# A change to a kernel

A Trainium2 kernel in raw Bass for eight cores. Each change is traced through the code before it is run; then its result is given, and at the end why.

## The inputs

From the reference program:

~~~python
D_MODEL = 1024
BATCH = 4
SEQ = 4096
DEPTH = 2
FOURIER_GROUPS = 4
FOURIER_GROUP_DIM = D_MODEL // 8
FOURIER_WIDTH = FOURIER_GROUPS * FOURIER_GROUP_DIM
DIFF_HEADS = 4
DIFF_QK_DIM = D_MODEL // 16
DIFF_V_DIM = 2 * DIFF_QK_DIM
DIFF_WIDTH = DIFF_HEADS * DIFF_V_DIM
DIFF_QK_WIDTH = DIFF_HEADS * 2 * DIFF_QK_DIM
EVEN_IN_WIDTH = FOURIER_WIDTH + 2 * DIFF_QK_WIDTH + DIFF_WIDTH
EVEN_MIX_WIDTH = FOURIER_WIDTH + DIFF_WIDTH
Q_BLOCK = 128
REL_BUCKETS = 32
REL_MAX_DIST = 128
SGU_CHUNK = 128
SGU_GROUPS = 8
SGU_WIDTH = D_MODEL
SGU_GROUP_DIM = SGU_WIDTH // SGU_GROUPS
D_FF = ((-(-8 * D_MODEL // 3) + 255) // 256) * 256
RMS_EPS = 1e-6
N_EVEN = (DEPTH + 1) // 2
N_ODD = DEPTH // 2
kernel_name = 'hybrid_fourier_diffattn_sgu_encoder'
def setup_inputs(seed: int = 0) -> dict:
    key = jax.random.key(seed)
    ks = jax.random.split(key, 20)
    f32 = jnp.float32
    nrm = lambda k, shape, scale: jax.random.normal(k, shape, f32) * scale
    gain = lambda k, shape: 1.0 + 0.02 * jax.random.normal(k, shape, f32)
    return {
        'x': jax.random.normal(ks[0], (BATCH, SEQ, D_MODEL), f32),
        'rel_bias_table': nrm(ks[1], (REL_BUCKETS, DIFF_HEADS), 0.5),
        'norm_mix_g': gain(ks[2], (DEPTH, D_MODEL)),
        'norm_ffn_g': gain(ks[3], (DEPTH, D_MODEL)),
        'even_w_in': nrm(ks[4], (N_EVEN, D_MODEL, EVEN_IN_WIDTH), D_MODEL ** -0.5),
        'even_w_out': nrm(ks[5], (N_EVEN, EVEN_MIX_WIDTH, D_MODEL), EVEN_MIX_WIDTH ** -0.5),
        'diff_lambda': nrm(ks[6], (N_EVEN, 4, DIFF_QK_DIM), 0.1),
        'diff_subln_g': gain(ks[7], (N_EVEN, DIFF_V_DIM)),
        'odd_w_uv': nrm(ks[8], (N_ODD, D_MODEL, 2 * SGU_WIDTH), D_MODEL ** -0.5),
        'odd_v_norm_g': gain(ks[9], (N_ODD, SGU_WIDTH)),
        'odd_w_s': nrm(ks[10], (N_ODD, SGU_GROUPS, SGU_CHUNK, SGU_CHUNK), SGU_CHUNK ** -0.5),
        'odd_b_s': gain(ks[11], (N_ODD, SGU_GROUPS, SGU_CHUNK)),
        'odd_w_out': nrm(ks[12], (N_ODD, SGU_WIDTH, D_MODEL), SGU_WIDTH ** -0.5),
        'ffn_w1': nrm(ks[13], (DEPTH, D_MODEL, D_FF), D_MODEL ** -0.5),
        'ffn_w3': nrm(ks[14], (DEPTH, D_MODEL, D_FF), D_MODEL ** -0.5),
        'ffn_w2': nrm(ks[15], (DEPTH, D_FF, D_MODEL), D_FF ** -0.5),
        'final_norm_g': gain(ks[16], (D_MODEL,)),
    }
~~~

## The kernel

This version passes the check below. Parts that the changes do not touch are left out, as marked.

~~~python
import math
import numpy as np
import ml_dtypes
from contextlib import ExitStack
import concourse.bass as bass
import concourse.mybir as mybir
from concourse.bass_utils import run_bass_kernel_spmd
F32 = mybir.dt.float32
BF16 = mybir.dt.bfloat16
I32 = mybir.dt.int32
AF = mybir.ActivationFunctionType
ALU = mybir.AluOpType
D = 1024
S = 4096
NB = 4
DFF = 2816
NJ = DFF // 128
NP = NJ // 2
EPS = 1e-6
LAM_INIT0 = 0.8 - 0.6 * math.exp(-0.3 * 0)
class Count:
# ... lines 22 to 26 left out
    def up(self, *key):
        self.n += 1
        self.book[(self.name,) + key] = self.n
        return self.sem, 1
    def up16(self, *key):
        self.n += 16
        self.book[(self.name,) + key] = self.n
        return self.sem, 16
    def has(self, *key):
        return (self.name,) + key in self.book
    def at(self, *key):
        if self.book["counted"]:
            return self.sem, self.book[(self.name,) + key]
        return self.sem, self.book.get((self.name,) + key, 1)
    def now(self):
        return self.sem, self.n
# ... lines 43 to 46 left out
    def wait_ge(self, sem, n):
        if self.height.get(id(sem), 0) < n:
            self.height[id(sem)] = n
            self.eng.wait_ge(sem, n)
class Banks:
# ... lines 52 to 61 left out
    def take_two(self, *key):
        self.n += self.n % 2
        b, old0 = self.take(*key)
        _, old1 = self.take(*key)
# ... lines 66 to 71 left out
OSL = (slice(0, 2048, 4), slice(2, 2048, 4), slice(1, 1024, 2), slice(1025, 2048, 2))
# ... lines 73 to 76 left out
            1: [(3 + i, 9 + 4 * i) for i in range(6)],
            2: [(7 + i, 9 + 4 * i) for i in range(6)],
            3: [(16, 5), (11, 9), (12, 13), (13, 17), (14, 21), (31, 25), (15, 29)]}
# ... lines 80 to 86 stand in the diff
    return 16 * (t // 2) + PAIRS[g][t % 2]
def key_order(qc):
    near_at = {p: kt for kt, p in NEAR_POS[qc]}
# ... lines 90 to 110 left out
def side_plan():
    queue = []
    for c in range(4):
        queue += [("dft", c, fi) for fi in range(4)] + ([("skip", 1)] if c < 3 else [])
# ... lines 115 to 117 left out
    count = {"dft": 8, "q2": 8, "k2": 8, "v2": 16, "k3": 8, "q3": 8, "op0": 4, "op1": 4, "at": 4, "nt": 8}
# ... lines 119 to 124 left out
    rows = []
# ... lines 126 to 158 left out
    return rows, [("at", 3, 3)] + queue + [("op1", t, p) for t in range(12, 16) for p in range(3)]
# ... lines 160 to 165 left out
def build_pass(nc, book):
    def din(name, shape, dt=F32):
        return nc.dram_tensor(name, list(shape), dt, kind="ExternalInput").ap()
    x = din("x", [S, D])
    w_in_d = din("w_in", [D, 2048])
    w_out0_d = din("w_out0", [D, D])
    w_uv_d = din("w_uv", [D, 2048])
    w_out1_d = din("w_out1", [D, D])
    w1_d = [din("w1_%d" % l, [D, DFF]) for l in range(2)]
    w3_d = [din("w3_%d" % l, [D, DFF]) for l in range(2)]
    w2_d = [din("w2_%d" % l, [DFF, D]) for l in range(2)]
# ... lines 177 to 181 left out
    dft_d = din("dft", [4, 2, 1024, 512], BF16)
    cheb_d = din("cheb", [128, 128], BF16)
    jrev_d = din("jrev", [128, 128], BF16)
    wown_d = din("wown", [128, 4, 1152])
    woth_d = din("woth", [128, 4, 3, 512])
# ... lines 187 to 192 stand in the diff
    es = ExitStack()
    with es:
        arena = es.enter_context(nc.sbuf_tensor("arena", [128, 431 * 256], BF16))
        psum = es.enter_context(nc.psum_tensor("psum", [128, 4096], F32))
        def count(name):
            return Count(nc, es, name, book)
        def view(off_kib, shape, dt):
            esz = 2 if dt == BF16 else 4
            n = 1
            for s_ in shape[1:]:
                n *= s_
            o = int(off_kib * 512)
            a = arena[:, o:o + n * esz // 2]
            if dt == F32:
                a = a.bitcast(F32)
            if len(shape) == 3:
                a = a.rearrange("p (a b) -> p a b", a=shape[1])
            elif len(shape) == 4:
                a = a.rearrange("p (a b c) -> p a b c", a=shape[1], b=shape[2])
            return a
# ... lines 213 to 223 left out
        wside_in = {nm: count("w%s_in" % nm) for nm in ("k2", "q2", "k3", "q3", "v23", "oa")}
        wfs_in = [count("wfs%d_in" % i) for i in range(4)]
        eb_in = count("eb_in")
# ... lines 227 to 232 stand in the diff
        wuv_in = [count("wuv%d_in" % cb) for cb in range(4)]
        wo1_in = count("wo1_in")
        gate_in = [count("wsT_in"), count("bsb_in"), count("gvT_in")]
# ... lines 236 to 245 left out
        grp = count("matmul_group")
        ev_act = count("bank_emptied_act")
        ev_dve = count("bank_emptied_dve")
        lam_exp = count("lam_exp")
        logits = count("logits")
# ... lines 251 to 257 left out
        side = count("side_item")
# ... lines 259 to 262 left out
        gate_sum = count("gate_sum")
        gate_mul = count("gate_mul")
        snap = count("partial_copied")
# ... lines 266 to 272 stand in the diff
                return None
            if key[0] in ("Y0", "Y1", "Z0", "Z1"):
                return block_sum.at("11" if key[0][0] == "Y" else "12", int(key[0][1]), *key[1:])
            if key[0] == "W1":
                return gated.at("21", *key[1:])
            return ev_act.at(*key) if ev_act.has(*key) else ev_dve.at(*key)
# ... lines 279 to 324 left out
        wv23 = view(189, [128, 8, 256], BF16)
# ... lines 326 to 328 left out
        w_oa = view(72, [128, 4, 1024], BF16)
# ... lines 330 to 339 left out
        hn2 = [view(o_, [128, 1024], BF16) for o_ in (108, 110)]
        hnT_ = view(84, [128, 8, 1024], BF16)
        T1, T2, T4 = (view(o_, [128, 4, 512], BF16) for o_ in (100, 104, 108))
        B11, B12 = hnT_[:, 0:4, 0:512], hnT_[:, 0:4, 512:1024]
        B21, B22 = hnT_[:, 4:8, 0:512], hnT_[:, 4:8, 512:1024]
# ... lines 345 to 353 stand in the diff
        w_uv = {0: view(179, [128, 8, 512], BF16), 2: view(133, [128, 8, 512], BF16), 3: view(189, [128, 8, 512], BF16)}
        w_o1 = [view(64 + 2 * kk, [128, 1024], BF16) for kk in range(8)]
        uT = view(112, [128, 8, 1024], BF16)
        yT = view(147, [128, 8, 1024], BF16)
        vn = [view(163 + 2 * i, [128, 1024], BF16) for i in range(8)]
        wsTf = view(141, [128, 8, 128], F32)
        wsr = [view(o_, [128, 8, 128], BF16) for o_ in (145, 211)]
        bsb = view(80, [128, 8, 128], F32)
        svt = view(207, [128, 8, 128], F32)
        gfin = view(141, [128, 1024], F32)
        ot = [view(o_, [128, 1024], F32) for o_ in (133, 137, 189, 193)]
        oh = [view(207 + 2 * i, [128, 512], F32) for i in range(2)]
        Lq = [psum[:, 0:1024], psum[:, 1024:2048]]
        own4 = hnT.rearrange("p k (f t c) -> p k f t c", f=2, t=16)
        banks = Banks(book)
        def raw_of(a):
            return (a - 8) % 3 if a >= 8 else (2 if a == 1 else 3)
# ... lines 371 to 374 left out
        def tensor():
# ... lines 376 to 378 left out
            def enter(*key):
                b, old = banks.take(*key)
                if old is not None and old[0] != "warm":
                    pe.wait_ge(*emptied(old))
                return b
            def warm_up(n):
# ... lines 385 to 388 left out
                for _ in range(n):
                    mm(bank(b, 256), lhsT=ident, rhs=warm, start=True, stop=True)
            def turn(n):
                b = enter("tr", n)
                pe.wait_ge(*normed.at("in", n))
                for kk in range(8):
                    i = nc.tensor.transpose(out=bank_bf(b)[:, kk * 128:(kk + 1) * 128], in_=hn[n % 3][:, kk * 128:(kk + 1) * 128], identity=ident)
# ... lines 396 to 447 left out
            def fold(a):
# ... lines 449 to 562 left out
            def side_work(item, lo, hi, n, b):
# ... lines 564 to 587 left out
                for m in range(lo, hi):
# ... lines 589 to 601 left out
                    elif kind == "v2":
                        t, kk = m // 8, m % 8
# ... lines 604 to 645 left out
            def free_bank(*key):
                b, old = banks.take(*key)
                if old is not None:
# ... lines 649 to 652 left out
                    else:
                        pe.wait_ge(*emptied(old))
                return b
            def turn_nt(st, t):
                b = free_bank("nt", st, t)
                pe.wait_ge(*normed.at("nt", st, t))
                for kk in range(8):
                    i = nc.tensor.transpose(out=bank_bf(b)[:, kk * 128:(kk + 1) * 128], in_=nt_slot(st, t)[:, kk * 128:(kk + 1) * 128], identity=ident)
                i.then_inc(*grp.up("nt", st, t))
            def up(l, blk):
                st = 4 * l + blk
                tail = list(SIDE_TAIL) if st == 0 else []
                for p in range(NP):
                    sl = (blk * NP + p) % 2
                    W, Y, Z = [0, 0], [0, 0], [0, 0]
                    def product(name, w, b, first, left, right):
                        for kk in range(4):
                            i = mm(bank(b), lhsT=left[:, kk, :], rhs=right[:, kk, :], start=(first and kk == 0), stop=(kk == 3), skip_group_check=True)
                        i.then_inc(*grp.up(name, w, l, blk, p))
                    for w in range(2):
                        W[w] = free_bank("W%d" % w, l, blk, p)
                        pe.wait_ge(*w13_in[sl][w].at(l, blk * NP + p))
# ... lines 675 to 703 stand in the diff
            def down(l, blk):
                st = NT_AFTER.get((l, blk))
                for g in range(16):
# ... lines 707 to 711 left out
                    for j in range(NJ):
                        if g == 0 and j == 0:
                            pe.wait_ge(*gated.at("12", l, blk, NP - 2))
                        if g in (0, 4) and j == 20:
                            pe.wait_ge(*gated.at("21" if g == 0 else "12", l, blk, NP - 1))
                        i = mm(bank(b), lhsT=GT[j][:, t * 128:(t + 1) * 128], rhs=W2h[half][j], start=(j == 0), stop=(j == NJ - 1))
# ... lines 718 to 720 left out
            def gate_v(blk, t):
                for half in range(2):
                    b = free_bank("gv", blk, t, half)
                    pe.wait_ge(*wuv_in[2 + half].at())
                    pe.wait_ge(*emptied(("nt", 2 + blk, t)))
                    for kk in range(8):
                        i = mm(bank(b), lhsT=hnT_[:, kk, t * 128:(t + 1) * 128], rhs=w_uvk[2 + half][kk], start=(kk == 0), stop=(kk == 7))
                    i.then_inc(*grp.up("gv", blk, t, half))
            def gate_u(blk, c):
                for tc in range(2):
                    b = free_bank("gu", blk, c, tc)
                    pe.wait_ge(*wuv_in[c // 4].at())
# ... lines 733 to 915 left out
                    square(hres[:, tile, :], 4 + st % 2, i).then_inc(*sq.up("nt", st, i))
            def take_nt(st, t):
                take(("nt", st, t), hnT_[:, :, t * 128:(t + 1) * 128], bank_bf(banks.of("nt", st, t)).rearrange("p (a b) -> p a b", a=8))
            def up(l, blk):
                nst = 4 * l + 1 if blk == 0 else 2 if l == 0 else None
                for p in range(NP):
                    at = (l, blk, p)
                    before = (l, blk, p - 1) if p else (l, blk - 1, NP - 1) if blk else (l - 1, 1, NP - 1) if l else None
                    def copy_part(i, w, name):
                        act.wait_ge(*grp.at(name, w, *at))
                        if before is not None:
                            act.wait_ge(*gated.at(("11", "12", "22")[i - 1], *before))
                        nc.scalar.copy(out=part[w][i - 1], in_=bank(banks.of("W%d" % w, *at))).then_inc(*snap.up(str(i), w, *at))
                    def silu_part(i, block):
                        act.wait_ge(*block_sum.at(block, 0, *at))
                        nc.scalar.activation(out=part[0][i - 1], in_=part[0][i - 1], func=AF.Silu).then_inc(*silu_set.up(block, *at))
                    copy_part(1, 0, "P1")
                    copy_part(1, 1, "P1")
                    silu_part(1, "11")
                    copy_part(2, 0, "P6")
                    copy_part(2, 1, "P6")
                    copy_part(3, 0, "P7")
                    silu_part(3, "22")
                    copy_part(3, 1, "P7")
                    act.wait_ge(*grp.at("P4", 0, *at))
                    if before is not None:
                        act.wait_ge(*gated.at("21", *before))
                    nc.scalar.activation(out=sil21, in_=bank(banks.of("W0", *at)), func=AF.Silu).then_inc(*ev_act.up("W0", *at))
                    silu_part(2, "12")
                    if nst is not None and p >= NP - 4:
                        i = 2 * (p - NP + 4)
                        squares_nt(nst, (i, i + 1))
# ... lines 948 to 1003 left out
        def vector():
            dve = Queue(nc.vector)
            V = nc.vector
            def newton(st, n, inv_d, *key):
                SS, X, Y, T = (a[:, 0:n] for a in stat_set(st))
# ... lines 1009 to 1068 left out
            def fold(a):
# ... lines 1070 to 1076 left out
                V.tensor_tensor(out=Zf[:, 8 + a, 264:516], in0=lo[:, 260:512], in1=bk[:, 260:512], op=ALU.add).then_inc(*ev_dve.up("fold", a))
# ... lines 1078 to 1171 left out
            V.tensor_tensor(out=Zf[0:1, 0, 0:260], in0=rowz[0:1], in1=rowb[0:1, 0:260], op=ALU.add).then_inc(*row_set.up("add"))
# ... lines 1173 to 1213 left out
            def epilogue(it):
# ... lines 1215 to 1234 left out
                for qt in range(4):
                    O0 = Osb[:, qt * 129:qt * 129 + 128]
                    dve.wait_ge(*vch.now())
                    V.scalar_tensor_tensor(out=junkD, in0=O0, scalar=1.0, in1=O0, op0=ALU.mult, op1=ALU.mult, accum_out=stat_set(st)[0][:, qt:qt + 1]).then_inc(*vch.up())
                    yield
                dve.wait_ge(*vch.now())
                yield from newton(st, 4, 1.0 / 128, "o_rstd", it)
                dve.wait_ge(*vch.at("gsub"))
                if it >= 1:
                    dve.wait_ge(*side.at("at", *ITERS[it - 1]))
# ... lines 1245 to 1249 left out
            def steps(gen, n):
                for _ in range(n):
                    next(gen, None)
            def wf_piece(fi, half):
                hs_ = slice(half * 512, (half + 1) * 512)
                for i in range(2):
                    dve.wait_ge(*wfs_in[2 * (fi % 2) + i].at(fi))
                dve.wait_ge(*side.at("v2", 15))
                V.tensor_tensor(out=w_of[:, fi, hs_], in0=wfs[2 * (fi % 2)][:, hs_], in1=wfs[2 * (fi % 2) + 1][:, hs_], op=(ALU.add if fi < 2 else ALU.subtract)).then_inc(*wf_sum.up(fi, half))
            def apply_nt(st, t):
                dve.wait_ge(*gain_in.at("nt", st))
                dve.wait_ge(*vch.at("nt_rstd", st))
                if st == 0 and t >= 1:
                    dve.wait_ge(*side.at("nt", t - 1))
                elif t >= 2:
                    dve.wait_ge(*grp.at("nt", st, t - 2))
# ... lines 1266 to 1283 stand in the diff
                for G in (2 * c, 2 * c + 1):
                    if 268 <= G <= 308 and (G - 268) % 12 in (0, 4):
                        wf_piece((G - 268) // 12, (G - 268) % 12 // 4)
                    if 436 <= G <= 450 and G % 2 == 0:
                        i_ = (G - 436) // 2
                        dve.wait_ge(*ev_dve.at("op1", i_, 2))
                        if i_:
                            dve.wait_ge(*vch.at("nt_sq", i_ - 1))
                        V.scalar_tensor_tensor(out=junk, in0=hres[:, i_, :], scalar=1.0, in1=hres[:, i_, :], op0=ALU.mult, op1=ALU.mult, accum_out=stat_set(4)[0][:, i_:i_ + 1]).then_inc(*vch.up("nt_sq", i_))
                    if G == 452:
# ... lines 1294 to 1301 stand in the diff
                for row in SIDE_AT.get(c, ()):
                    if row[4] == row[5]:
                        take_side(row[2], 7)
                        if row[2] == ("k2", 7):
                            V.memset(Vp[1][:, :, :, 128:129], 1.0).then_inc(*const_set.up("ones1"))
                    if row[2] == ("dft", 0, 3) and row[3] == 4:
                        dve.wait_ge(*side.at("dft", 0, 2))
                        V.tensor_tensor(out=Zf[0:1, 0, 0:260], in0=rowz[0:1], in1=rowb[0:1, 0:260], op=ALU.subtract).then_inc(*row_set.up("sub"))
                if c % 16 == 15:
                    steps(epi, 1000)
                    copy_o(c // 16)
# ... lines 1313 to 1322 stand in the diff
            def take_nt(st, t):
                take(("nt", st, t), hnT_[:, :, t * 128:(t + 1) * 128], bank_bf(banks.of("nt", st, t)).rearrange("p (a b) -> p a b", a=8))
            def add_res(key, tile, half):
# ... lines 1326 to 1345 stand in the diff
                        inst = V.tensor_tensor(out=part[w][i - 1], in0=bank(banks.of("%s%d" % (bank_name, w), *at)), in1=part[w][i - 1], op=ALU.add)
                        inst.then_inc(*block_sum.up(name, w, *at))
                    def gate_block(name, i, jj, tc):
# ... lines 1349 to 1371 stand in the diff
            def down(l, blk):
                st = NT_AFTER.get((l, blk))
# ... lines 1374 to 1384 left out
            def gate_s(blk, t):
                apply_nt(3 + blk, t)
                dve.wait_ge(*ev_act.at("gs", blk, t))
                dve.wait_ge(*gate_in[1].at())
                V.tensor_tensor(out=yT[:, :, t * 128:(t + 1) * 128], in0=svt, in1=bsb, op=ALU.add).then_inc(*gate_sum.up(blk, t))
            def gate_m(blk, t):
                dve.wait_ge(*gate_sum.at(blk, t))
                dve.wait_ge(*ev_act.at("gu", blk, 7, t // 4))
                V.tensor_tensor(out=yT[:, :, t * 128:(t + 1) * 128], in0=yT[:, :, t * 128:(t + 1) * 128], in1=uT[:, :, t * 128:(t + 1) * 128], op=ALU.mult).then_inc(*gate_mul.up(blk, t))
            def gate(blk):
                root_nt(3 + blk)
                for i in range(2):
                    dve.wait_ge(*sq.at("gv", blk, 4 * i + 3))
# ... lines 1398 to 1401 left out
                for t in range(1, 8):
# ... lines 1403 to 1405 left out
                    if t >= 2:
                        for half in range(2):
# ... lines 1408 to 1432 stand in the diff
                all_steps(newton(tile % 2, 1, 1.0 / D, "fin", tile))
                dve.wait_ge(*gfin_in.at())
# ... lines 1435 to 1437 left out
                V.scalar_tensor_tensor(out=ot[tile % 4], in0=hres[:, tile, :], scalar=stat_set(tile % 2)[2][:, 0:1], in1=gfin, op0=ALU.mult, op1=ALU.mult).then_inc(*normed.up("out", tile))
            SS, X, Y, T = stat_set(2)
            for half in range(2):
                hs_ = slice(half * 512, (half + 1) * 512)
# ... lines 1442 to 1447 left out
                dve.wait_ge(*ev_dve.now())
                V.scalar_tensor_tensor(out=junk[:, hs_], in0=hres[:, 15, hs_], scalar=1.0, in1=hres[:, 15, hs_], op0=ALU.mult, op1=ALU.mult, accum_out=SS[:, half:half + 1]).then_inc(*vch.up())
                dve.wait_ge(*vch.now())
                if half == 0:
                    V.tensor_scalar(out=X[:, 1:2], in0=SS[:, 0:1], scalar1=1.0 / D, scalar2=EPS, op0=ALU.mult, op1=ALU.add).then_inc(*vch.up())
            X1, Xh, Y, T = X[:, 0:1], X[:, 2:3], Y[:, 0:1], T[:, 0:1]
            V.scalar_tensor_tensor(out=X1, in0=SS[:, 1:2], scalar=1.0 / D, in1=X[:, 1:2], op0=ALU.mult, op1=ALU.add).then_inc(*vch.up())
            dve.wait_ge(*vch.now())
            V.tensor_scalar(out=Y.bitcast(I32), in0=X1.bitcast(I32), scalar1=1, scalar2=None, op0=ALU.arith_shift_right).then_inc(*vch.up())
            dve.wait_ge(*vch.now())
            V.tensor_scalar(out=Y.bitcast(I32), in0=Y.bitcast(I32), scalar1=-1.0, scalar2=float(0x5f3759df), op0=ALU.mult, op1=ALU.add).then_inc(*vch.up())
            V.tensor_scalar(out=Xh, in0=X1, scalar1=-0.5, scalar2=None, op0=ALU.mult).then_inc(*vch.up())
            for _ in range(3):
                dve.wait_ge(*vch.now())
                V.scalar_tensor_tensor(out=T, in0=Y, scalar=Xh, in1=Y, op0=ALU.mult, op1=ALU.mult).then_inc(*vch.up())
                dve.wait_ge(*vch.now())
                V.scalar_tensor_tensor(out=Y, in0=T, scalar=1.5, in1=Y, op0=ALU.add, op1=ALU.mult).then_inc(*vch.up())
            dve.wait_ge(*vch.now())
            for half in range(2):
                hs_ = slice(half * 512, (half + 1) * 512)
                V.scalar_tensor_tensor(out=oh[half], in0=hres[:, 15, hs_], scalar=Y, in1=gfin[:, hs_], op0=ALU.mult, op1=ALU.mult).then_inc(*normed.up("half", half))
        def gpsimd():
            pool = Queue(nc.gpsimd)
            rows = lambda d: d.rearrange("(k p) c -> p k c", p=128)
# ... lines 1472 to 1475 left out
            nc.gpsimd.dma_start(out=wk_s, in_=rows(w_in_d[:, 1024:1280])).then_inc(*wqkv_in["k"].up16())
            pool.wait_ge(*xin[1][1].at(1))
            nc.gpsimd.dma_start(out=wv_s, in_=rows(w_in_d[:, 1536:1792])).then_inc(*wqkv_in["v"].up16())
            nc.gpsimd.dma_start(out=wq_s, in_=rows(w_in_d[:, 512:768])).then_inc(*wqkv_in["q"].up16())
# ... lines 1480 to 1483 left out
            nc.gpsimd.dma_start(out=wk2, in_=rows(w_in_d[:, 1280:1408])).then_inc(*wside_in["k2"].up16())
            nc.gpsimd.dma_start(out=wq2, in_=rows(w_in_d[:, 768:896])).then_inc(*wside_in["q2"].up16())
# ... lines 1486 to 1510 stand in the diff
            pool.wait_ge(*grp.at("d", 0, 1, 7, 1))
            nc.gpsimd.dma_start(out=w_uv[0], in_=rows(w_uv_d[:, 0:512])).then_inc(*wuv_in[0].up16())
            for kk in range(8):
                nc.gpsimd.dma_start(out=w_uvk[1][kk], in_=w_uv_d[kk * 128:(kk + 1) * 128, 512:1024]).then_inc(*wuv_in[1].up16())
# ... lines 1515 to 1529 stand in the diff
            def load_x(g):
                for t in range(4):
                    if g >= 2:
                        sp.wait_ge(*normed.at("in", 4 * (g - 2) + t))
                    dma(out=xt[g % 2][:, t, :], in_=xv[:, tile_of(4 * g + t), :]).then_inc(*xin[g % 2][t].up16(g))
            def load_gain(st):
                dma(out=(gvF if st else gv0), in_=gvecs_d[1 + st // 2:2 + st // 2, :].partition_broadcast(128)).then_inc(*gain_in.up16("nt", st))
            def load_w2a(l):
                for o_, j0, j1 in W2A_PIECES:
                    dma(out=view(o_, [128, j1 - j0, 512], BF16), in_=w2s_d[l][0, :, j0:j1, :]).then_inc(*w2a_in.up16(l))
            def load_w2b(l, blk):
                for o_, j0, j1 in W2B_PIECES:
                    dma(out=view(o_, [128, j1 - j0, 512], BF16), in_=w2s_d[l][1, :, j0:j1, :]).then_inc(*w2b_in.up16(l, blk))
            load_x(0)
            dma(out=gvec, in_=gvecs_d[0:1, :].partition_broadcast(128)).then_inc(*gain_in.up16("x"))
            load_x(1)
            dma(out=cheb, in_=cheb_d).then_inc(*fconst_in[0].up16())
            dma(out=jrev, in_=jrev_d).then_inc(*fconst_in[1].up16())
# ... lines 1548 to 1551 left out
            dma(out=lam_sb, in_=lam_d.partition_broadcast(128)).then_inc(*lam_in[0].up16())
            dma(out=gsub, in_=subg_d.partition_broadcast(128)).then_inc(*lam_in[1].up16())
            dma(out=bconst, in_=bconst_d).then_inc(*lam_in[2].up16())
            load_x(6)
            load_x(7)
            def load_tab(c, w):
                dma(out=tabs[w], in_=dft_d[c, w].rearrange("(a p) n -> p a n", p=128)).then_inc(*tab_in[w].up16(c))
            def load_eb(G):
                dma(out=EB, in_=wown_d[:, ITERS[G // 32][0], :]).then_inc(*eb_in.up16(G))
            def load_ebo(G):
                dma(out=EBo, in_=woth_d[:, ITERS[G // 32][0], bias_of(G)[1], :]).then_inc(*ebo_in.up16(G))
# ... lines 1563 to 1575 left out
            for c in range(256):
                for G in (2 * c, 2 * c + 1):
                    if G + 1 in HEAD_STARTS:
                        sp.wait_ge(*prob_dve.at(near_run_end(G + 1)))
                        load_eb(G + 1)
                    for i, use in enumerate(EBO_USES[1:]):
                        if G == EBO_USES[i] + 2:
                            sp.wait_ge(*prob_dve.at(EBO_USES[i]))
                            load_ebo(use)
                    if G == 258:
                        sp.wait_ge(*logits.at(255))
                        sp.wait_ge(*value.at(255))
                        load_wf(0)
                        load_wf(1)
                    if G in (274, 286):
                        fi = 2 + (G - 274) // 12
                        sp.wait_ge(*wf_sum.at(fi - 2, 1))
                        load_wf(fi)
                    for t in range(4, 16):
                        if G == 316 + 3 * (t - 3):
                            dma(out=hres[:, t, :], in_=xv[:, t, :]).then_inc(*res_in[t].up16())
                    if G == 316:
                        sp.wait_ge(*side.at("q3", 3))
                        for t in range(4):
                            dma(out=hres[:, t, :], in_=xv[:, t, :]).then_inc(*res_in[t].up16())
                    if G == 434:
                        sp.wait_ge(*wf_sum.at(3, 1))
                        load_gain(0)
                for d in range(3):
                    if c == SIDE_START[("dft", d, 3)]:
                        sp.wait_ge(*side.at("dft", d, 2))
                        load_tab(d + 1, 0)
# ... lines 1608 to 1622 stand in the diff
            with nc.allow_non_contiguous_dma(reason="tiny transposed gain vector"):
                dma(out=gvT, in_=gvecs_d[5:6, :].rearrange("o (g c) -> (o c) g", g=8)).then_inc(*gate_in[2].up16())
            sp.wait_ge(*normed.at("nt", 2, 7))
# ... lines 1626 to 1643 stand in the diff
            sp.wait_ge(*normed.at("half", 0))
            dma(out=out_d[15 * 128:16 * 128, 0:512], in_=oh[0]).then_inc(*out_st[4].up16())
            for tile in range(11, 15):
                sp.wait_ge(*out_st[tile % 4].at(tile))
            sp.wait_ge(*out_st[4].at())
            sp.wait_ge(*out_st[5].at())
        RES_DONE = {1: lambda tile: ev_dve.at("op1", tile, 2), 2: lambda tile: ev_dve.at("d", 0, 0, tile, 1), 3: lambda tile: ev_dve.at("d", 0, 1, tile - 8, 1),
                    4: lambda tile: ev_dve.at("o", 0, tile, 1), 5: lambda tile: ev_dve.at("o", 1, tile - 8, 1)}
# ... lines 1652 to 1672 left out
def _const_tables(hf):
    j = np.arange(1024, dtype=np.int64)
    dft = np.zeros((4, 2, 1024, 512))
    for c, sl in enumerate((slice(0, 2048, 4), slice(2, 2048, 4), slice(1, 1024, 2), slice(1025, 2048, 2))):
# ... lines 1677 to 1679 left out
        dft[c, 0] = sgn * np.cos(ang) / 64.0
        dft[c, 1] = sgn * np.sin(ang) / 64.0
# ... lines 1682 to 1694 left out
    return dict(dft=bf(dft), cheb=bf(cheb), jrev=bf(jrev))
# ... lines 1696 to 1771 left out
~~~

## The check

Each version is built for the chip and then run in the instruction-level simulator with its race detector on. The run must end, and the outputs must be finite and agree with the reference within bounds. A version can fail by a data race, a semaphore race, a deadlock, NaN or inf, wrong values, a read of memory that it has not written, or a refusal by the build. The simulator fills memory that was never written with NaN and refuses most reads of bytes that still belong to an earlier tile. The race detector takes semaphore waits and drains, with what follows from them, as order. Queue order serves between TensorE's matmuls and transposes, except in the row-tile case below; on another engine it does not order a compute instruction's write after an earlier compute instruction's read, whatever the distance. It also counts as data races, when nothing orders them, two engines on one PSUM bank and 32-partition quadrant, reads included; two matmuls from different row tiles of one tiling mode into one bank and quadrant; and two Pool instructions in which different Q7 cores both read or both write the same 16 partitions, the cores being counted from each operand's start partition. A wait on an engine's compute instruction covers its earlier compute instructions. Most reads of SBUF or PSUM bytes last written under another tensor's name are refused, padding included.

## Change 1, to the kernel above

~~~diff
--- before.py
+++ after.py
@@ -80,7 +80,8 @@
 PIECES = ((0, 384), (384, 384), (768, 256))
 GT_OFF = [64, 66, 68, 70, 80, 82] + [112 + 2 * j for j in range(10)] + [72, 74, 76, 78, 179, 181]
 W2A_PIECES = ((149, 0, 16), (183, 16, 22))
-W2B_PIECES = ((165, 0, 14), (147, 14, 16), (197, 16, 18), (213, 18, 20), (132, 20, 21), (199, 21, 22))
+W2B_PIECES = ((165, 0, 14), (147, 14, 16), (196, 16, 20), (132, 20, 21), (214, 21, 22))
+WV23_AT, WOA_AT = 9, 28
 NT_AFTER = {(0, 0): 1, (0, 1): 2, (1, 0): 5}
 def tile_of(n):
     g, t = n // 4, n % 4
@@ -187,6 +188,7 @@
     bconst_d = din("bconst", [128, 12])
     wsT_d = din("wsT", [128, 8, 128])
     bs_d = din("bs", [1, 1024])
+    wcs_d = [nc.dram_tensor("wcs_%d" % l, [NP, 2, 128, 7, 512], BF16).ap() for l in range(2)]
     w2s_d = [nc.dram_tensor("w2s_%d" % l, [2, 128, NJ, 512], BF16).ap() for l in range(2)]
     out_d = nc.dram_tensor("out", [2048, D], F32, kind="ExternalOutput").ap()
     xv = x.rearrange("(n p) d -> p n d", p=128)
@@ -227,6 +229,10 @@
         ebo_in = count("ebo_in")
         res_in = [count("res%d_in" % t) for t in range(16)]
         w13_in = [[count("w%d_in%d" % (w, sl)) for w in (1, 3)] for sl in range(2)]
+        wraw_in = [count("wraw_in%d" % i) for i in range(2)]
+        wsum_made = count("wsum_made")
+        wraw_out = [count("wraw_out%d" % i) for i in range(2)]
+        wsum_out = count("wsum_out")
         w2_cast = [count("w2_cast%d" % l) for l in range(2)]
         w2a_in = count("w2a_in")
         w2b_in = count("w2b_in")
@@ -266,7 +272,6 @@
         block_sum = count("block_sum")
         silu_set = count("silu_set")
         gated = count("gated")
-        w_sum = count("weight_sum")
         t_sum = count("token_sum")
         def emptied(key):
             if key[0] == "warm":
@@ -345,9 +350,11 @@
         T3 = B12
         GT = [view(o_, [128, 1024], BF16) for o_ in GT_OFF]
         W2h = [[view(o_ + j - j0, [128, 512], BF16) for o_, j0, j1 in pieces for j in range(j0, j1)] for pieces in (W2A_PIECES, W2B_PIECES)]
-        w13 = [view(o_, [128, 2, 8, 256], BF16) for o_ in (133, 189)]
-        wsum = [view(o_, [128, 3, 2, 512], BF16).rearrange("p s w (k c) -> p s w k c", k=4) for o_ in (141, 207)]
-        part = [[view(165 + 2 * i, [128, 512], F32) for i in range(3)], [view(o_, [128, 512], F32) for o_ in (173, 175, 213)]]
+        w7 = [[view(o_, [128, 7, 4, 128], BF16) for o_ in os_] for os_ in ((133, 140), (189, 207))]
+        A11_, A12_, S3_, A22_, S1_, S2_, S4_ = range(7)
+        wraw = [view(o_, [128, 8, 256], BF16) for o_ in (207.5, 211.5)]
+        wsums = view(197, [128, 3, 4, 128], BF16)
+        part = [[view(165 + 2 * i, [128, 512], F32) for i in range(3)], [view(o_, [128, 512], F32) for o_ in (173, 175, 197)]]
         sil21 = view(171, [128, 512], F32)
         w_uv1_off = (128, 129, 130, 131, 187, 188, 197, 198)
         w_uvk = [[view(o_ + kk, [128, 512], BF16) for kk in range(8)] for o_ in (179,)] + [[view(o_, [128, 512], BF16) for o_ in w_uv1_off]] + [[view(o_ + kk, [128, 512], BF16) for kk in range(8)] for o_ in (133, 189)]
@@ -675,29 +682,26 @@
                         if p == 0 and w == 0:
                             for t in range(4):
                                 pe.wait_ge(*emptied(("nt", st, t) if st else ("nt", t)))
-                        product("P1", w, W[w], True, w13[sl][:, w, 0:4, 0:128], B11)
+                        product("P1", w, W[w], True, w7[sl][w][:, A11_], B11)
                         Y[w] = free_bank("Y%d" % w, l, blk, p)
-                        product("P2", w, Y[w], True, w13[sl][:, w, 4:8, 0:128], B21)
+                        product("P2", w, Y[w], True, w7[sl][w][:, A12_], B21)
                     for w in range(2):
                         pe.wait_ge(*snap.at("1", w, l, blk, p))
-                        pe.wait_ge(*w_sum.at("S2", l, blk * NP + p))
                         pe.wait_ge(*t_sum.at(2, st))
-                        product("P6", w, W[w], False, wsum[sl][:, 1, w], T2)
+                        product("P6", w, W[w], False, w7[sl][w][:, S2_], T2)
                     for w in range(2):
                         Z[w] = free_bank("Z%d" % w, l, blk, p)
-                        product("P5", w, Z[w], True, wsum[sl][:, 0, w], T1)
+                        product("P5", w, Z[w], True, w7[sl][w][:, S1_], T1)
                         pe.wait_ge(*snap.at("2", w, l, blk, p))
-                        pe.wait_ge(*w_sum.at("S3", l, blk * NP + p))
                         pe.wait_ge(*t_sum.at(3, st))
-                        product("P7", w, W[w], False, w13[sl][:, w, 0:4, 128:256], T3)
+                        product("P7", w, W[w], False, w7[sl][w][:, S3_], T3)
                     for w in range(2):
                         pe.wait_ge(*snap.at("3", w, l, blk, p))
                         pe.wait_ge(*t_sum.at(4, st))
-                        product("P4", w, W[w], False, w13[sl][:, w, 4:8, 128:256], T4)
+                        product("P4", w, W[w], False, w7[sl][w][:, A22_], T4)
                         pe.wait_ge(*block_sum.at("22", w, l, blk, p))
-                        pe.wait_ge(*w_sum.at("S4", l, blk * NP + p))
-                        product("P3", w, Z[w], False, wsum[sl][:, 2, w], B22)
-                    for _ in range(3 if p >= 3 else 0):
+                        product("P3", w, Z[w], False, w7[sl][w][:, S4_], B22)
+                    for _ in range(5 if p >= 5 else 0):
                         if tail:
                             item = tail.pop(0)
                             side_work(item, 0, 4, 4, free_bank(*item))
@@ -1266,18 +1270,6 @@
                 elif st > 1:
                     dve.wait_ge(*grp.at("nt", st - 1, 7))
                 V.scalar_tensor_tensor(out=nt_slot(st, t), in0=hres[:, nt_tile(st, t), :], scalar=stat_set(4 + st % 2)[2][:, t:t + 1], in1=(gvF if st else gv0), op0=ALU.mult, op1=ALU.mult).then_inc(*normed.up("nt", st, t))
-            def weight_sums(l, p):
-                raw_, s_ = w13[p % 2], wsum[p % 2]
-                A11, A21 = raw_[:, :, 0:4, 0:128], raw_[:, :, 0:4, 128:256]
-                A12, A22 = raw_[:, :, 4:8, 0:128], raw_[:, :, 4:8, 128:256]
-                for w in range(2):
-                    dve.wait_ge(*w13_in[p % 2][w].at(l, p))
-                V.tensor_tensor(out=s_[:, 0], in0=A21, in1=A22, op=ALU.add).then_inc(*w_sum.up("S1", l, p))
-                dve.wait_ge(*w_sum.now())
-                V.tensor_tensor(out=s_[:, 1], in0=s_[:, 0], in1=A11, op=ALU.subtract).then_inc(*w_sum.up("S2", l, p))
-                V.tensor_tensor(out=A21, in0=A11, in1=A21, op=ALU.subtract).then_inc(*w_sum.up("S3", l, p))
-                dve.wait_ge(*w_sum.at("S2", l, p))
-                V.tensor_tensor(out=s_[:, 2], in0=A12, in1=s_[:, 1], op=ALU.subtract).then_inc(*w_sum.up("S4", l, p))
             epi = iter(())
             root = iter(())
             for c in range(256):
@@ -1294,8 +1286,6 @@
                         dve.wait_ge(*vch.at("nt_sq", 7))
                         root = newton(4, 8, 1.0 / D, "nt_rstd", 0)
                     if 462 <= G <= 504 and (G - 462) % 6 == 0:
-                        if G == 462:
-                            steps(epi, 12)
                         apply_nt(0, (G - 462) // 6)
                     if biased(G):
                         bias_mul(G)
@@ -1313,10 +1303,9 @@
                     epi = epilogue(c // 16)
                 if 226 <= c < 230:
                     steps(root, 3)
+                    steps(epi, 1)
                 else:
-                    steps(epi, 3)
-                if c == 251:
-                    weight_sums(0, 0)
+                    steps(epi, 5 if 230 <= c < 237 else 3)
             def root_nt(st):
                 dve.wait_ge(*sq.at("nt", st, 7))
                 all_steps(newton(4 + st % 2, 8, 1.0 / D, "nt_rstd", st))
@@ -1326,20 +1315,21 @@
                 hs_ = slice(half * 512, (half + 1) * 512)
                 dve.wait_ge(*grp.at(*key))
                 V.tensor_tensor(out=hres[:, tile, hs_], in0=bank(banks.of(*key)), in1=hres[:, tile, hs_], op=ALU.add).then_inc(*ev_dve.up(*key))
-            def token_sums(st):
-                for t in range(8):
-                    dve.wait_ge(*emptied(("nt", st, t) if st else ("nt", t)))
-                V.tensor_tensor(out=T1, in0=B12, in1=B11, op=ALU.subtract).then_inc(*t_sum.up(1, st))
-                dve.wait_ge(*t_sum.now())
-                V.tensor_tensor(out=T2, in0=B22, in1=T1, op=ALU.subtract).then_inc(*t_sum.up(2, st))
-                V.tensor_tensor(out=T3, in0=B22, in1=B12, op=ALU.subtract).then_inc(*t_sum.up(3, st))
-                dve.wait_ge(*t_sum.at(2, st))
-                V.tensor_tensor(out=T4, in0=B21, in1=T2, op=ALU.subtract).then_inc(*t_sum.up(4, st))
+            def token_sums(st, first):
+                if first:
+                    for t in range(8):
+                        dve.wait_ge(*emptied(("nt", st, t) if st else ("nt", t)))
+                    V.tensor_tensor(out=T1, in0=B12, in1=B11, op=ALU.subtract).then_inc(*t_sum.up(1, st))
+                    dve.wait_ge(*t_sum.now())
+                    V.tensor_tensor(out=T2, in0=B22, in1=T1, op=ALU.subtract).then_inc(*t_sum.up(2, st))
+                else:
+                    V.tensor_tensor(out=T3, in0=B22, in1=B12, op=ALU.subtract).then_inc(*t_sum.up(3, st))
+                    dve.wait_ge(*t_sum.at(2, st))
+                    V.tensor_tensor(out=T4, in0=B21, in1=T2, op=ALU.subtract).then_inc(*t_sum.up(4, st))
             def up(l, blk):
                 tail = list(SIDE_TAIL) if l == 0 and blk == 0 else []
                 for p in range(NP):
                     at = (l, blk, p)
-                    q = blk * NP + p
                     def block(name, w, i, bank_name, group):
                         dve.wait_ge(*snap.at(str(i), w, *at))
                         dve.wait_ge(*grp.at(group, w, *at))
@@ -1349,23 +1339,27 @@
                         dve.wait_ge(*silu_set.at(name, *at))
                         dve.wait_ge(*block_sum.at(name, 1, *at))
                         V.tensor_tensor(out=GT[2 * p + jj][:, tc * 512:(tc + 1) * 512], in0=part[1][i - 1], in1=part[0][i - 1], op=ALU.mult).then_inc(*gated.up(name, *at))
+                    if p == 0:
+                        token_sums(4 * l + blk, True)
                     block("11", 0, 1, "Y", "P2")
                     block("11", 1, 1, "Y", "P2")
+                    if p == 0:
+                        token_sums(4 * l + blk, False)
                     gate_block("11", 1, 0, 0)
+                    if l == 0 and blk == 0 and p < 5:
+                        steps(epi, 3)
                     block("22", 0, 3, "Z", "P5")
                     block("22", 1, 3, "Z", "P5")
                     gate_block("22", 3, 1, 1)
-                    if q + 1 < 2 * NP:
-                        weight_sums(l, q + 1)
+                    if l == 0 and blk == 0 and p < 5:
+                        steps(epi, 3 if p < 4 else 100)
                     block("12", 0, 2, "Z", "P3")
                     dve.wait_ge(*grp.at("P4", 1, *at))
                     dve.wait_ge(*ev_act.at("W0", *at))
                     V.tensor_tensor(out=GT[2 * p + 1][:, 0:512], in0=bank(banks.of("W1", *at)), in1=sil21, op=ALU.mult).then_inc(*gated.up("21", *at))
                     block("12", 1, 2, "Z", "P3")
                     gate_block("12", 2, 0, 1)
-                    if l == 0 and blk == 0 and p < 3:
-                        steps(epi, 14)
-                    for _ in range(3 if p >= 3 else 0):
+                    for _ in range(5 if p >= 5 else 0):
                         if tail:
                             item = tail.pop(0)
                             take_side(item, banks.of(*item))
@@ -1408,25 +1402,18 @@
                             add_res(("o", blk, t - 2, half), 8 * blk + t - 2, half)
                     if (t - 1) % 2:
                         take_nt(3 + blk, t - 1)
-                if blk == 1:
-                    dve.wait_ge(*grp.at("gs", 1, 7))
-                    weight_sums(1, 0)
                 for t in (6, 7):
                     for half in range(2):
                         add_res(("o", blk, t, half), 8 * blk + t, half)
                 take_nt(3 + blk, 7)
-            token_sums(0)
             up(0, 0)
             down(0, 0)
-            token_sums(1)
             up(0, 1)
             down(0, 1)
             gate(0)
             gate(1)
-            token_sums(4)
             up(1, 0)
             down(1, 0)
-            token_sums(5)
             up(1, 1)
             def finish(tile):
                 dve.wait_ge(*sq.at("fin", tile))
@@ -1486,25 +1473,46 @@
             pool.wait_ge(*normed.at("in", 31))
             nc.gpsimd.dma_start(out=wk3, in_=rows(w_in_d[:, 1408:1536])).then_inc(*wside_in["k3"].up16())
             nc.gpsimd.dma_start(out=wq3, in_=rows(w_in_d[:, 896:1024])).then_inc(*wside_in["q3"].up16())
-            pool.wait_ge(*side.at("dft", 3, 3))
-            nc.gpsimd.dma_start(out=wv23, in_=rows(w_in_d[:, 1792:2048])).then_inc(*wside_in["v23"].up16())
-            pool.wait_ge(*logits.at(255))
-            nc.gpsimd.dma_start(out=w_oa, in_=rows(w_out0_d[512:1024, :])).then_inc(*wside_in["oa"].up16())
-            for l in range(2):
-                for j in range(NJ):
-                    nc.gpsimd.dma_start(out=w2s_d[l][:, :, j, :].rearrange("h p c -> p h c"), in_=w2_d[l][j * 128:(j + 1) * 128, :].rearrange("p (h c) -> p h c", h=2)).then_inc(*w2_cast[l].up16())
-            def load_w13(l, p):
-                cs = slice((p % NP) * 256, (p % NP + 1) * 256)
-                nc.gpsimd.dma_start(out=w13[p % 2][:, 0, :, :], in_=rows(w1_d[l][:, cs])).then_inc(*w13_in[p % 2][0].up16(l, p))
-                nc.gpsimd.dma_start(out=w13[p % 2][:, 1, :, :], in_=rows(w3_d[l][:, cs])).then_inc(*w13_in[p % 2][1].up16(l, p))
-            def ffn_loads(l):
-                for p in range(2, 2 * NP):
-                    pool.wait_ge(*grp.at("P3", 1, l, (p - 2) // NP, (p - 2) % NP))
-                    load_w13(l, p)
-            pool.wait_ge(*side.at("op0", 15, 2))
-            load_w13(0, 0)
-            load_w13(0, 1)
-            ffn_loads(0)
+            pool.wait_ge(*ev_dve.at("fold", 1))
+            def raw_load(u):
+                b, l, p = u % 2, u // (2 * NP), u // 2 % NP
+                if u >= 2:
+                    pool.wait_ge(*wraw_out[b].at(u - 2))
+                nc.gpsimd.dma_start(out=wraw[b], in_=rows((w1_d, w3_d)[u % 2][l][:, p * 256:(p + 1) * 256])).then_inc(*wraw_in[b].up16(u))
+            def raw_sums(u):
+                b, l, p, w = u % 2, u // (2 * NP), u // 2 % NP, u % 2
+                A11, A21 = wraw[b][:, 0:4, 0:128], wraw[b][:, 0:4, 128:256]
+                A12, A22 = wraw[b][:, 4:8, 0:128], wraw[b][:, 4:8, 128:256]
+                S1, S2, S4 = wsums[:, 0], wsums[:, 1], wsums[:, 2]
+                pool.wait_ge(*wraw_in[b].at(u))
+                if u >= 1:
+                    pool.wait_ge(*wsum_out.at(u - 1))
+                nc.gpsimd.tensor_tensor(out=S1, in0=A21, in1=A22, op=ALU.add).then_inc(*wsum_made.up("S1", u))
+                pool.wait_ge(*wsum_made.at("S1", u))
+                nc.gpsimd.tensor_tensor(out=S2, in0=S1, in1=A11, op=ALU.subtract).then_inc(*wsum_made.up("S2", u))
+                nc.gpsimd.tensor_tensor(out=A21, in0=A11, in1=A21, op=ALU.subtract).then_inc(*wsum_made.up("S3", u))
+                pool.wait_ge(*wsum_made.at("S2", u))
+                nc.gpsimd.tensor_tensor(out=S4, in0=A12, in1=S2, op=ALU.subtract).then_inc(*wsum_made.up("S4", u))
+                place = wcs_d[l][p, w].rearrange("q s (k c) -> q (s k) c", k=4)
+                nc.gpsimd.dma_start(out=place[:, 0:8, :], in_=wraw[b][:, :, 0:128]).then_inc(*wraw_out[b].up16(u))
+                pool.wait_ge(*wsum_made.at("S3", u))
+                nc.gpsimd.dma_start(out=place[:, 8:16, :], in_=wraw[b][:, :, 128:256]).then_inc(*wraw_out[b].up16(u))
+                pool.wait_ge(*wsum_made.at("S4", u))
+                nc.gpsimd.dma_start(out=place[:, 16:28, :], in_=wsums.rearrange("q s k c -> q (s k) c")).then_inc(*wsum_out.up16(u))
+            def w2_to_bf16(l, j):
+                nc.gpsimd.dma_start(out=w2s_d[l][:, :, j, :].rearrange("h p c -> p h c"), in_=w2_d[l][j * 128:(j + 1) * 128, :].rearrange("p (h c) -> p h c", h=2)).then_inc(*w2_cast[l].up16())
+            raw_load(0)
+            for u in range(4 * NP):
+                if u + 1 < 4 * NP:
+                    raw_load(u + 1)
+                raw_sums(u)
+                w2_to_bf16(u // NJ, u % NJ)
+                if u == WV23_AT:
+                    pool.wait_ge(*side.at("dft", 3, 3))
+                    nc.gpsimd.dma_start(out=wv23, in_=rows(w_in_d[:, 1792:2048])).then_inc(*wside_in["v23"].up16())
+                if u == WOA_AT:
+                    pool.wait_ge(*logits.at(255))
+                    nc.gpsimd.dma_start(out=w_oa, in_=rows(w_out0_d[512:1024, :])).then_inc(*wside_in["oa"].up16())
             pool.wait_ge(*grp.at("P3", 1, 0, 1, NP - 1))
             nc.gpsimd.dma_start(out=w_uv[2], in_=rows(w_uv_d[:, 1024:1536])).then_inc(*wuv_in[2].up16())
             nc.gpsimd.dma_start(out=w_uv[3], in_=rows(w_uv_d[:, 1536:2048])).then_inc(*wuv_in[3].up16())
@@ -1515,15 +1523,10 @@
             for kk in range(8):
                 nc.gpsimd.dma_start(out=w_o1[kk], in_=w_out1_d[kk * 128:(kk + 1) * 128, :]).then_inc(*wo1_in.up16())
             for blk in range(2):
-                if blk == 1:
-                    pool.wait_ge(*grp.at("gv", 1, 7, 1))
-                    load_w13(1, 0)
-                    load_w13(1, 1)
                 pool.wait_ge(*gate_in[0].at())
                 for t in range(2):
                     pool.wait_ge(*vch.at("gv_rstd", blk, 0))
                     nc.gpsimd.tensor_scalar(out=wsr[t], in0=wsTf, scalar1=stat_set(2)[2][:, t:t + 1], scalar2=1.0, op0=ALU.mult, op1=ALU.mult).then_inc(*ws_pool.up(blk, t))
-            ffn_loads(1)
         def sync():
             sp = Queue(nc.sync)
             dma = nc.sync.dma_start
@@ -1608,15 +1611,34 @@
                     if c == SIDE_START[("dft", d, 3)] + 2:
                         sp.wait_ge(*side.at("dft", d, 3))
                         load_tab(d + 1, 1)
+            def load_w7(l, q, ws=(0, 1)):
+                for w in ws:
+                    dma(out=w7[q % 2][w].rearrange("q s k c -> q (s k c)"), in_=wcs_d[l][q % NP, w].rearrange("q s c -> q (s c)")).then_inc(*w13_in[q % 2][w].up16(l, q))
+            def up_loads(l, blk):
+                for p in range(2, NP):
+                    sp.wait_ge(*grp.at("P3", 1, l, blk, p - 2))
+                    load_w7(l, blk * NP + p)
+            def down_loads(l, blk):
+                sp.wait_ge(*gated.at("12", l, blk, NP - 1))
+                load_w2b(l, blk)
+                if blk == 0:
+                    load_w7(l, NP)
+                    load_w7(l, NP + 1)
+            sp.wait_ge(*side.at("op0", 15, 2))
+            for u in (4 * NP - 2, 4 * NP - 1):
+                sp.wait_ge(*wraw_out[u % 2].at(u))
+                sp.wait_ge(*wsum_out.at(u))
+            load_w7(0, 0)
+            load_w7(0, 1)
             for blk in range(2):
+                up_loads(0, blk)
                 if blk == 0:
                     sp.wait_ge(*w2_cast[0].at())
                     sp.wait_ge(*side.at("op1", 15, 2))
                     load_w2a(0)
                 sp.wait_ge(*grp.at("P3", 1, 0, blk, NP - 1))
                 load_gain(1 + blk)
-                sp.wait_ge(*gated.at("12", 0, blk, NP - 1))
-                load_w2b(0, blk)
+                down_loads(0, blk)
             sp.wait_ge(*grp.at("d", 0, 1, 7, 1))
             dma(out=wsTf, in_=wsT_d).then_inc(*gate_in[0].up16())
             dma(out=bsb.rearrange("p g c -> p (g c)"), in_=bs_d.partition_broadcast(128)).then_inc(*gate_in[1].up16())
@@ -1626,18 +1648,24 @@
             load_gain(3)
             sp.wait_ge(*normed.at("nt", 3, 7))
             load_gain(4)
+            sp.wait_ge(*grp.at("gv", 1, 7, 1))
+            load_w7(1, 0, (0,))
+            sp.wait_ge(*grp.at("gs", 1, 7))
+            sp.wait_ge(*gate_sum.at(1, 7))
+            load_w7(1, 0, (1,))
+            load_w7(1, 1)
             for blk in range(2):
                 if blk == 0:
                     sp.wait_ge(*w2_cast[1].at())
                     sp.wait_ge(*grp.at("o", 1, 7, 1))
                     load_w2a(1)
+                up_loads(1, blk)
                 sp.wait_ge(*grp.at("P3", 1, 1, blk, NP - 1))
                 if blk == 0:
                     load_gain(5)
                 else:
                     dma(out=gfin, in_=gvecs_d[4:5, :].partition_broadcast(128)).then_inc(*gfin_in.up16())
-                sp.wait_ge(*gated.at("12", 1, blk, NP - 1))
-                load_w2b(1, blk)
+                down_loads(1, blk)
             for tile in range(15):
                 sp.wait_ge(*normed.at("out", tile))
                 dma(out=out_d[tile * 128:(tile + 1) * 128, :], in_=ot[tile % 4]).then_inc(*out_st[tile % 4].up16(tile))
~~~

### Trace

1. Hunks in order.
 - `W2B_PIECES` becomes (165,0–14), (147,14–16), (196,16–20), (132,20–21), (214,21–22), and `WV23_AT`, `WOA_AT` appear.
 - DRAM scratch `wcs_d` is added, with semaphores `wraw_in`, `wsum_made`, `wraw_out`, `wsum_out`; `w_sum` goes.
 - `w13`/`wsum` become `w7` at 133, 140, 189, 207; `wraw` is at 207.5 and 211.5, `wsums` at 197, and `part[1][2]` moves from 213 to 197.
 - PE products index `w7`; tail items go from 3 per p (p>=3) to 5 per p (p>=5).
 - On VectorE `weight_sums` goes, `epi` steps are redistributed, and `token_sums` is split inside `up`.
 - Pool forms the sums and stores them in `wcs_d`; SP loads `w7` and has new waits.

2. Weight indices. `wcs_d[l][p, w]` is [128,7,512]; `place` is [128,28,128]. `place[:, 0:8]` takes `wraw[b][:, :, 0:128]`, which is A11 then A12 (slots 0, 1). `place[:, 8:16]` takes columns 128:256, S3 then A22 (2, 3). `place[:, 16:28]` takes S1, S2, S4 (4, 5, 6). This agrees with `A11_, A12_, S3_, A22_, S1_, S2_, S4_ = range(7)`. P1..P7 pick the operands that the removed lines picked, so the values match.

3. Pool pipeline. For u=0: `raw_load(0)`, `raw_load(1)`, sums, three stores. For u=1, `raw_load(2)` waits `wraw_out[0].at(0)`, which is 32 because both stores share the key. `wsums` is rewritten only after `wsum_out.at(u - 1)`. S3 writes A21 in place after S1, which read it, is waited through `wsum_made.at("S1", u)`. S4 of u is waited before its store, so the later `raw_load(u+2)` cannot overtake that read of A12. Every Pool operand starts at partition 0 in SBUF, so the cores split alike; no PSUM is touched. At u=43 there is no further load. `w2_to_bf16(u // NJ, u % NJ)` covers l=0 for u 0..21 and l=1 for 22..43. The loop is sound.

4. Does SP read `wcs_d` or overwrite `wraw` too early? SP waits `wraw_out[u % 2]` and `wsum_out` for u=42 and 43, the last counts. `w7[1][1]` (207–214) overlaps `wraw`, and these waits cover all stores from it. The earlier owners of 197–200 and 207–215.5 during attention are in lines left out, so nothing is claimed there.

5. `w7` slots. Each is 7·4·128·2 = 7168 bytes, 7 KiB: 133–140, 140–147, 189–196, 207–214. `wraw[1]` ends at 215.5 KiB, exactly the arena's 431·512 = 220672 bytes. Load p waits `P3` w=1 of p-2, the last product reading that slot. Block 1 loads q=11 into slot 1 and q=12 into slot 0 after `gated.at("12", l, 0, 10)`, which follows P3 of p=10. PE waits `w13_in[sl][w]` before P1 and P2 for both w, which covers the removed `w_sum` waits.

6. `token_sums` split. T3 is B12 in place; T1, which reads B12, is waited by `t_sum.now()` in the first half. PE's P6 needs T2, P5 uses T1 after P6's wait on count 2, and P7 waits T3. VectorE makes T1 and T2 before any wait on P2, and T3 and T4 after waits on P2 only. No cycle arises.

7. Tail and epilogue. VectorE runs `epi` out at p=4 with 100 steps; the first tail item is popped after p=5. Totals after p=7 are 13 both ways, which is the whole tail, so the ACT squares at p 7..10 do not wait longer. Items drain after that p's banks are emptied, so the bank rotation closes. The contents of `epilogue` are partly left out.

8. `W2B` against its neighbours. The pieces now hold j=16 at 196–197, 17 at 197, 18 at 198, 19 at 199. `part[1][2]` (197–199) is last read by the "22" gate before `gated "12"`, which `load_w2b` waits for. `w7[1][0]` stops at 196 and 214 starts where `w7[1][1]` ends. Who else owns 196–197? `w_uv[3]` is `view(189, [128, 8, 512], BF16)`, 8·512·2 = 8192 bytes, so 189–197. `w_uvk[3][7]` is at 196. `ot[3]`, at 193 with 4 KiB, also reaches 197.

9. Question: is the `w_uv[3]` load ordered against W2B of block (0,1)? Pool: `pool.wait_ge(*grp.at("P3", 1, 0, 1, NP - 1))`, then the DMAs into `w_uv[2]` and `w_uv[3]`. SP: `sp.wait_ge(*gated.at("12", 0, blk, NP - 1))` inside `down_loads(0, 1)`, then `load_w2b(0, 1)`, which writes j=16 at 196–197. Both waits are met at the end of up(0,1). Pool waits for neither `w2b_in` nor a down(0,1) group before this load; its wait on `grp.at("d", 0, 1, 7, 1)` comes after it and guards only `w_uv[0]`. SP does not wait on `wuv_in[3]`. So two DMAs write the same 1 KiB per partition with nothing between them, and the Trainium skill's DMA page says nothing orders DMAs across engines; the completion semaphore is the only order.

10. PE makes it worse: down(0,1) reads `W2h[half][j]` with half 1, j=16, for its later groups while `w_uv[3]`'s DMA may be writing it. In the old layout j=16 was at 197, just past `w_uv[3]`, so the old pair was disjoint.

11. A second place: `finish` writes `ot[3]` (193–197), and down(1,1) reads j=16 at 196. The calls of `finish` are left out, so this stays a likely second race only.

12. Weighing. The `w_uv[3]` and W2B overlap rests wholly on printed addresses and waits, and is unordered on every schedule. It is expected to be reported as a data race at the end of layer 0's second block. Wrong sums in down(0,1) or in the v gate would be its numerical face, but the detector should report first. No earlier certain fault was found, so the forecast is a data race.

Verdict before the run: it fails with a data race (chance of passing: 4 in 100).

### Result

The version failed with a data race.

~~~text
RaceCondition: Single-core race (core 0)
WRITE(arena) without proper synchronization with prior op WRITE(arena) that updates wuv3_in to 16, but this WRITE only waited on wuv3_in >= 0. Both are SDMA packets (numbered per (queue, engine) ring, over the whole run, in the order their producers registered them): prior is packets on SWDGE queue 0 (qPoolDynamic) engines 0,1,2,3,4,5,6,7,8,9,10,11,12,13,14,15 (#231 on engine 0); current is packets on HWDGE queue of SP (qSPDynamicHW) engines 0,1,2,3,4,5,6,7,8,9,10,11,12,13,14,15 (#146 on engine 0): different DMA queues, and nothing but a waited semaphore orders packets across queues. Remedy: w [cut]
Prior Instruction I-22986 :  PL DMACopy out=[dt.bfloat16@arena_set+96768:[[110336, 128], [512, 8], [1, 512]]] in=[dt.float32@w_uv_set+1536:[[2048, 128], [262144, 8], [1, 512]]] queue=qPoolDynamic mode=Copy oob_is_err=True cce_op=AluOpType.bypass single_packet=False ant_dge_precooked=False  update:S[wuv3_in]+=16
Current Instruction I-23245 :  SP DMACopy out=[dt.bfloat16@arena_set+100352:[[110336, 128], [1, 2048]]] in=[dt.bfloat16@w2s_0_set+1449984:[[11264, 128], [1, 2048]]] queue=qSPDynamicHW mode=Copy oob_is_err=True cce_op=AluOpType.bypass single_packet=False ant_dge_precooked=True  update:S[w2b_in]+=16
~~~

## Trying a fix

Step 9 found it: the prior `wuv3_in` write spans 189–197, the current `w2b_in` write starts at 100352·2 bytes, 196 KiB. `w_uv[3]` must follow the last down(0,1) read. Step 11's `ot[3]` gets dead `w7[1][1]` space, and `oh[1]` gives way to it.

~~~diff
--- before.py
+++ after.py
@@ -369,6 +369,6 @@
         svt = view(207, [128, 8, 128], F32)
         gfin = view(141, [128, 1024], F32)
-        ot = [view(o_, [128, 1024], F32) for o_ in (133, 137, 189, 193)]
-        oh = [view(207 + 2 * i, [128, 512], F32) for i in range(2)]
+        ot = [view(o_, [128, 1024], F32) for o_ in (133, 137, 189, 209)]
+        oh = [view(o_, [128, 512], F32) for o_ in (207, 193)]
         Lq = [psum[:, 0:1024], psum[:, 1024:2048]]
         own4 = hnT.rearrange("p k (f t c) -> p k f t c", f=2, t=16)
@@ -1516,6 +1516,6 @@
             pool.wait_ge(*grp.at("P3", 1, 0, 1, NP - 1))
             nc.gpsimd.dma_start(out=w_uv[2], in_=rows(w_uv_d[:, 1024:1536])).then_inc(*wuv_in[2].up16())
+            pool.wait_ge(*grp.at("d", 0, 1, 7, 1))
             nc.gpsimd.dma_start(out=w_uv[3], in_=rows(w_uv_d[:, 1536:2048])).then_inc(*wuv_in[3].up16())
-            pool.wait_ge(*grp.at("d", 0, 1, 7, 1))
             nc.gpsimd.dma_start(out=w_uv[0], in_=rows(w_uv_d[:, 0:512])).then_inc(*wuv_in[0].up16())
             for kk in range(8):
~~~

The last down group orders the `W2B` write and reads before `w_uv[3]`. `ot[3]` takes 209–213 and `oh` takes 207–209 and 193–195, all clear of `W2B`; VectorE's last `P3` wait covers the old `w7` readers. No count changes. A cycle would need a v-gate product inside down(0,1), which is unlikely. Faults later than the reported one, in layer 1 or in left-out lines, remain the main risk. Chance of passing: 76 in 100.

The patched version passed the check.

The pass confirms step 9's cause, and the patch cures it. It gives up the overlap of the `w_uv[3]` load with down(0,1), for seven slices that did not need the wait. The new wait is on a matmul group, so it orders the W2B write before the `w_uv[3]` load only through PE's own wait for `w2b_in`. That wait and the order of the down groups stand in left-out lines. No run tested the `ot` and `oh` hunks alone, so the step 11 race is not proven. That no v-gate product runs inside down(0,1) was a guess at left-out lines. The patched version was not run on a chip.

## Why change 1 failed

The deciding rule is that the queues do not order DMAs issued from different queues, and the order to rely on is a waited completion semaphore; the Trainium skill's DMA page says so. Before the change no wait stood between these two loads either. The addresses protected them, since j=16 lay at 197, where `w_uv[3]` ends.

A chip is harmed too. Both contents are needed, in `down(0, 1)` and in `gate_v`, and whichever write lands last can spoil the other operand.

The trace in hindsight. The forecast was right, and step 9 decided it. Its remark that Pool's wait on `grp.at("d", 0, 1, 7, 1)` guards only `w_uv[0]` is false, since the loads of `w_uvk[1]` and `w_o1` follow the same wait; the finding does not rest on it.

The total after p=7, 13 both ways, recounts correctly. Step 7's "do not wait longer" is unproven: before p=7's own tail the counts are 10 against 12, and the ACT tail lines are left out. Step 6's "after waits on P2 only" is incomplete: `block` also waits for `snap` "1", the ACT copies of P1, which need neither T3 nor T4, so its conclusion stands.

Step 11's second fault, `ot[3]` at 193–197 against W2B's j=16, rested on the left-out `finish` calls and was reported by no run. The patched version lacks that overlap, since `ot[3]` moves to 209–213. The earlier owners that step 4 left open stay unseen, but the patched version passed with those addresses unchanged.

To carry over. When a buffer is repacked, compare its new byte range with every other view that shares those addresses, and for each overlap look for waits, direct or through another engine, that put the later write after the earlier write and after the last reads of it. Two loads released by the same stage's end are not ordered by that.
